# A change to a kernel

A Trainium2 kernel in raw Bass. Each change is traced through the code before it is run; then its result is given, and at the end why.

## The inputs

From the reference program:

~~~python
D_MODEL = 1024
BATCH = 1
SEQ = 256
DEPTH = 2
N_BRANCH = 4
BRANCH_W = 256
GM_GROUPS = 4
GM_CHUNK = 128
GM_GD = BRANCH_W // GM_GROUPS
POOL_WINDOWS = (2, 4, 8, 16)
POOL_GD = BRANCH_W // len(POOL_WINDOWS)
ATT_HEADS = 4
ATT_HD = BRANCH_W // ATT_HEADS
IDX_HEADS = 4
IDX_HD = 32
TOPK_MAX = 256
Q_BLOCK = 128
REL_BUCKETS = 32
REL_MAX_DIST = 128
CONV_K = 31
D_FF = 2816
EPS = 1e-6
IN_SIZES = (2 * BRANCH_W, BRANCH_W, BRANCH_W, BRANCH_W, BRANCH_W, IDX_HEADS * IDX_HD, IDX_HD, IDX_HEADS, 2 * BRANCH_W, N_BRANCH * D_MODEL)
IN_COLS = 2 * BRANCH_W + 4 * BRANCH_W + IDX_HEADS * IDX_HD + IDX_HD + IDX_HEADS + 2 * BRANCH_W + N_BRANCH * D_MODEL
HEAD_DIM = 64
ROPE_DIM = HEAD_DIM // 4
ROPE_THETA = 500000.0
NEG_INF = -1e30
RMS_EPS = 1e-6
NSA_HEADS = 4
NSA_CMP_LEN = 32
NSA_CMP_STRIDE = 16
NSA_CMP_HIDDEN = 128
NSA_SEL_LEN = 64
NSA_SEL_TOPK = 16
NSA_WINDOW = 512
NSA_FORCE_SCORE = 1e4
DIL_PATTERNS = ((128, 1), (512, 4), (2048, 16))
DIL_HEADS_PER_GROUP = 2
def setup_inputs(seed=0):
    out = dict(first_inputs(seed))
    for name, value in second_inputs(seed + 1).items():
        if name != "x":
            out[name + "_2"] = value
    return out
def setup_inputs(seed=0):
    import zlib
    import numpy as np
    out = dict(_drawn_inputs(seed))
    spreads = {}
    factors = {'gm_v_g': 3.156,
     'conv_b': 2.726,
     'conv_ln_b': 4.887,
     'ada_b_2': 5.201,
     'norm_g_2': 6.042,
     'nsa_cmp_pe_2': 8.0,
     'nsa_cmp_w1_2': 2.702,
     'fox_f_bias_2': 3.029}
    for name, (base, spread) in spreads.items():
        noise = np.random.default_rng([zlib.crc32(name.encode()), seed]).standard_normal(out[name].shape)
        drawn = base * np.exp(spread * noise) if base else spread * noise
        out[name] = jnp.asarray(drawn.astype(out[name].dtype))
    for name, factor in factors.items():
        out[name] = (out[name] * factor).astype(out[name].dtype)
    return out
~~~

## The kernel

This version passes the check below. Parts that the changes do not touch are left out, as marked.

~~~python
from contextlib import ExitStack
from dataclasses import dataclass
import numpy as np
import concourse.bass as bass
from concourse import mybir
F32 = mybir.dt.float32
F32R = mybir.dt.float32r
ALU = mybir.AluOpType
ACT = mybir.ActivationFunctionType
AX = mybir.AxisListType
P = 128
D = 1024
C = D // P
# ... lines 14 to 17 left out
RING = 3
UNITS = 33
SLOT = 2096
# ... lines 21 to 23 left out
POOL_TAPS = 13
CAUSAL = P + T
SPAN = ((0, P), (P, T))
V_GATE, V_U, U_GATE, POOL_U, Q_U, K_U, IDX_U, CONV_A, CONV_G, GATES1, BR1, OUT1 = 0, 1, 2, 3, 4, 5, 6, 7, 8, 9, 25, 29
COLS1 = [(256, 256), (1280, 256), (0, 256), (512, 256), (768, 256), (1024, 256), (1536, 164), (1700, 256), (1956, 256)]
COLS1 += [(2212 + 256 * i, 256) for i in range(16)]
DV_U, FV_U, NQ_U, KV_U, DQK_U, DVF_U, VG_U, FQK_U, W1_U, GATES2, BR2, OUT2 = 0, 1, 2, 3, 4, 7, 8, 9, 12, 14, 26, 29
# ... lines 31 to 99 left out
    def done(self, who, what):
        names = self.order.setdefault(who, {})
        assert (self.stage, what) not in names, (self.stage, what)
        names[self.stage, what] = len(names) + 1
        self.newest[who] = what, self.stage
        return 1
    def at(self, who, what, stage=None):
        return 1 if self.known is None else self.known[who][stage or self.stage, what]
# ... lines 108 to 113 left out
def program(nc, known, i, out):
    m = Counts(known)
    at, done = m.at, m.done
    with ExitStack() as ctx:
# ... lines 118 to 121 left out
        raw = sb("raw", [P, RING, SLOT])
# ... lines 123 to 127 left out
        T8 = sb("T8", [P, C, T])
# ... lines 129 to 162 left out
        G = place("block1", 32, T)
# ... lines 164 to 199 left out
        G2 = place("block2", 24, T)
# ... lines 201 to 243 left out
        ps = ctx.enter_context(nc.psum_tensor("ps", [P, 8, 512], F32))
        g_dram = nc.dram_tensor("bias_by_distance", [4, 512], F32, kind="Internal").ap()
        rows_dram = nc.dram_tensor("gain_rows", [DEPTH, 72, P], F32, kind="Internal").ap()
        raw_ready = [sem(f"raw_ready{k}") for k in range(RING)]
        hi_ready = sem("hi_ready")
        lo_ready = sem("lo_ready")
        unit_used = sem("unit_used")
# ... lines 251 to 263 left out
        pe_done, act_done, dve_done, pool_done = sem("pe_done"), sem("act_done"), sem("dve_done"), sem("pool_done")
# ... lines 265 to 280 left out
        def _(sp):
            def load(n, pieces):
                slot = n % RING
                if n >= RING:
                    sp.wait_ge(lo_ready, n - RING + 1)
                assert len(pieces) == 2
                for dst, src in pieces:
                    sp.dma_start(dst(slot), src).then_inc(raw_ready[slot], 16)
            def cols(slot, a, b, n):
                return raw[:, slot, 0:8 * n].rearrange("p (c n) -> p c n", n=n)[:, :, a:b]
            def gate_up(w, g, half):
                view = w.rearrange("(c p) n -> p c n", p=P)[:, 4 * half:4 * half + 4, :]
                return [(lambda s, k=k: raw[:, s, 0:2048].rearrange("p (c k n) -> p c k n", c=4, k=2)[:, :, k, :],
                         view[:, :, FF * k + T * g:FF * k + T * g + T]) for k in range(2)]
            def down(w, g):
                view = w.rearrange("(k p) n -> p k n", p=P)
                return [(lambda s, j=j: raw[:, s, D * j:D * j + D], view[:, 2 * g + j, :]) for j in range(2)]
            def halves(w, a, n):
                view = w.rearrange("(c p) n -> p c n", p=P)
                return [(lambda s, h=h: raw[:, s, 0:8 * n].rearrange("p (c n) -> p c n", n=n)[:, 4 * h:4 * h + 4, :],
                         view[:, 4 * h:4 * h + 4, a:a + n]) for h in range(2)]
            def out_part(w, j):
                view = w.rearrange("(c p) n -> p c n", p=P)
                return [(lambda s, h=h: raw[:, s, 1024 * h:1024 * h + 1024].rearrange("p (c n) -> p c n", n=512),
                         view[:, 4 * (j % 2) + 2 * h:4 * (j % 2) + 2 * h + 2, 512 * (j // 2):512 * (j // 2) + 512]) for h in range(2)]
            def rows(w, k):
                view = w.rearrange("(k p) n -> p k n", p=P)
                return [(lambda s, j=j: raw[:, s, 1024 * j:1024 * j + 1024], view[:, k + j, :]) for j in range(2)]
# ... lines 309 to 314 left out
            def mix1(s):
                l = s.l
                for u in range(UNITS):
                    if u < BR1:
                        load(s.base + u, halves(i["w_in"][l], *COLS1[u]))
                    elif u < OUT1:
                        load(s.base + u, rows(i["w_branch"][l, u - BR1], 0))
                    else:
                        load(s.base + u, out_part(i["w_out"][l], u - OUT1))
            def mix2(s):
                l = s.l
                for u in range(UNITS):
                    if u in (W1_U, W1_U + 1):
                        pieces = [(lambda s, kv=kv: raw[64 * kv:64 * kv + 64, s, 0:2048].rearrange("p (j n) -> p j n", n=P),
                                   i["nsa_cmp_w1_2"][l, kv, 1024 * (u - W1_U):1024 * (u - W1_U) + 1024, :]
                                   .rearrange("(j d) n -> d j n", d=64)) for kv in range(2)]
                    elif u < BR2:
                        parts = COLS2[u]
                        if len(parts) == 1:
                            pieces = halves(i["mix_w_in_2"][l], *parts[0])
                        else:
                            n = parts[0][1] + parts[1][1]
                            view = i["mix_w_in_2"][l].rearrange("(c p) n -> p c n", p=P)
                            pieces = []
                            for k, (a, w) in enumerate(parts):
                                o = 0 if k == 0 else parts[0][1]
                                pieces.append((lambda s, o=o, w=w, n=n: cols(s, o, o + w, n), view[:, :, a:a + w]))
# ... lines 342 to 351 stand in the diff
            m.stage = "setup"
            sp.dma_start(X[:, 0, :], i["x"][0, 0:P, :]).then_inc(x_in[0], 16)
            sp.dma_start(ident, i["ident"]).then_inc(ident_in, 16)
            sp.dma_start(X[:, 1, :], i["x"][0, P:T, :]).then_inc(x_in[1], 16)
# ... lines 356 to 369 left out
        def _(pool):
# ... lines 371 to 374 left out
            def inverse_root(what, dst, src):
                pool.wait_ge(dve_done, at("dve", what.replace("r", "v", 1)))
                nc.gpsimd.tensor_tensor(dst, src, neg_half[:, 0:src.shape[1]], ALU.pow).then_inc(pool_done, done("pool", what))
# ... lines 378 to 404 left out
            def load_vrow(block, l):
                def rows(dst, src):
                    pool.dma_start(dst, src).then_inc(vrow_in, 16)
                if block == 1:
                    for name, row in (("pool_scale", V1_PS), ("conv_b", V1_CB), ("conv_ln_g", V1_LG), ("conv_ln_b", V1_LB)):
                        rows(vrow[row:row + 2], i[name][l].rearrange("(c p) -> c p", p=P))
# ... lines 411 to 423 left out
            def scale_group(p_tile, g, slot):
# ... lines 425 to 429 left out
                last.then_inc(pool_done, done("pool", f"p {g}"))
            def conv_tail():
                pool.wait_ge(dve_done, at("dve", "convh"))
                for tap in range(31 - POOL_TAPS, 31):
                    first = tap == 31 - POOL_TAPS
                    w = spread(vec[:, V1_DW + 2 * tap:V1_DW + 2 * tap + 2], 2, T)
                    if tap > 32 - POOL_TAPS:
                        pool.wait_ge(pool_done, at("pool", f"tap {tap - 1}"))
                    nc.gpsimd.tensor_tensor(BT if first else REL, CH[:, :, tap:tap + T], w, ALU.mult)\
                        .then_inc(pool_done, done("pool", f"tap {tap}" if first else f"part {tap}"))
                    if not first:
                        pool.wait_ge(pool_done, at("pool", f"part {tap}"))
                        nc.gpsimd.tensor_tensor(BT, BT, REL, ALU.add).then_inc(pool_done, done("pool", f"tap {tap}"))
            def ffn(s):
# ... lines 444 to 449 left out
                if s.kind == "f1":
                    load_pre(s.index + 1)
                    if s.block == 1:
# ... lines 453 to 463 left out
                        nc.gpsimd.memset(CH[:, :, 0:30], 0.0).then_inc(pool_done, done("pool", "pads"))
                    else:
# ... lines 466 to 471 left out
                        nc.gpsimd.memset(KVC[:, T:T + 16], 0.0).then_inc(pool_done, done("pool", "pads"))
# ... lines 473 to 497 left out
                if rows_of(s) is not None:
                    l = rows_of(s)
                    pool.wait_ge(act_done, at("act", "gain rows"))
# ... lines 501 to 505 left out
            def mix(s):
                norm_tile(s.before, 1)
                m.stage = s.key
                for u in range(OUT1):
# ... lines 510 to 522 left out
                    if s.block == 1 and u in (BR1 + 1, BR1 + 2):
                        k = u - BR1
                        for b in range(4):
                            pair = slice(2 * b, 2 * b + 2)
                            pool.wait_ge(dve_done, at("dve", f"gated {k}" if b == 3 else f"gated {k} {b}"))
                            if k == 2:
# ... lines 529 to 541 stand in the diff
                load_pre(s.index + 1)
                load_shift(s.index + 1)
                following = STAGES[s.index + 1].key
                if following in ADA_BODIES:
# ... lines 546 to 548 left out
            nc.gpsimd.memset(eps, EPS).then_inc(pool_done, done("pool", "eps"))
            nc.gpsimd.memset(neg_half, -0.5).then_inc(pool_done, done("pool", "neg_half"))
            nc.gpsimd.memset(mean_w, 1.0 / 256).then_inc(pool_done, done("pool", "mean_w"))
# ... lines 552 to 557 left out
            pool.wait_ge(pool_done, at("pool", "neg_half"))
            norm_tile("setup", 0)
            m.stage = "setup"
            pool.wait_ge(act_done, at("act", "bias rows", "setup"))
# ... lines 562 to 569 left out
        def split_pieces(s, u, slot, dst):
            if s.kind == "m" and s.block == 1 and u == IDX_U:
                a, b = dst[:, slot, 0:8 * 260].rearrange("p (c n) -> p c n", n=260), raw[:, slot, 0:8 * 164].rearrange("p (c n) -> p c n", n=164)
# ... lines 573 to 580 left out
            return [(dst[:, slot, 0:n], raw[:, slot, 0:n])]
        @block_.scalar
        def _(act):
            def split_hi(s, u):
                n = s.base + u
                act.wait_ge(raw_ready[n % RING], 32 * (n // RING + 1))
                if n >= RING:
                    act.wait_ge(unit_used, n - RING + 1)
                for dst, src in split_pieces(s, u, n % RING, hi):
                    last = nc.scalar.activation(dst, src, ACT.Copy)
                last.then_inc(hi_ready, 1)
            def settle():
                act.wait_ge(act_done, at("act", *m.newest["act"]))
            def unit_out(s, u):
                act.wait_ge(unit_used, s.base + u + 1)
# ... lines 596 to 618 left out
            def normed(s, t):
                m.stage = s.key if s else "setup"
                scale = 32.0 if STAGES[s.index + 1 if s else 0].block == 1 else 1.0
                for a in range(2):
                    act.wait_ge(pe_done, at("pe", f"tn {t} {a}"))
                    turned = ps[:, 4 + 2 * t + a, :].rearrange("p (c k) -> p c k", c=4)
                    nc.scalar.activation(NH[:, 4 * a:4 * a + 4, tile_of(t)], turned, ACT.Copy, scale=scale).then_inc(act_done, done("act", f"nh {t} {a}"))
# ... lines 626 to 633 left out
                k = 2 * (g % 2)
                nc.scalar.activation(BH[:, k:k + 2, tile_of(t)], ps[:, 2 + t, 0:T].rearrange("p (a k) -> p a k", a=2), ACT.Copy)\
                    .then_inc(act_done, done("act", f"bh {g} {t}"))
            def ffn(s):
# ... lines 638 to 645 stand in the diff
                m.stage = s.key
                hidden(0, 0)
                if s.index == 0:
                    act.wait_ge(pe_done, at("pe", "TB"))
# ... lines 650 to 652 left out
                split_hi(s, 3)
                silu(s, 0, 1)
                split_hi(s, 4)
                hidden(0, 1)
                split_hi(s, 5)
# ... lines 658 to 660 left out
                split_hi(s, 6)
                hidden(1, 1)
                split_hi(s, 7)
                for g in range(2, NG - 1):
                    split_hi(s, unit_a(g + 1))
# ... lines 666 to 669 left out
                    if g == ROWS_BODY and rows_of(s) is not None:
                        act.wait_ge(pe_done, at("pe", "gain rows"))
                        nc.scalar.activation(vrow[0:72, :], ps[0:72, 3, 0:P], ACT.Copy).then_inc(act_done, done("act", "gain rows"))
# ... lines 673 to 675 left out
                    split_hi(s, unit_b(g + 1))
                    hidden(g, 1)
                    split_hi(s, unit_d(g))
                g = NG - 1
                split_hi(s, unit_d(g))
# ... lines 681 to 685 left out
                if s.index + 1 < len(STAGES):
                    new_squares(s, 0)
                    hidden(g, 1)
                    split_hi(STAGES[s.index + 1], 0)
                    normed(s, 0)
# ... lines 691 to 710 left out
            def evac1(s, u):
# ... lines 712 to 716 left out
                elif u == POOL_U:
                    act.wait_ge(pool_done, at("pool", "pads", m.stage[:2] + "f1"))
# ... lines 719 to 771 left out
            def evac2(s, u):
# ... lines 773 to 775 left out
                pair = bank.rearrange("p (a t) -> p a t", a=2)
# ... lines 777 to 800 left out
            def side2(s, work):
# ... lines 802 to 805 left out
                elif work == "ke":
                    act.wait_ge(dve_done, at("dve", "ke"))
                    act.wait_ge(pool_done, at("pool", "pads", m.stage[:2] + "f1"))
                    for kv in range(2):
                        rows = slice(64 * kv, 64 * kv + 64)
                        ins = nc.scalar.activation(KEH[rows, :, 16 * kv:16 * kv + 16], KE[rows].rearrange("p a t -> p (a t)")
# ... lines 812 to 850 left out
            def exps(block, works):
                for work in works:
# ... lines 853 to 856 left out
                        softmax_exp(P1, int(work[3:]), int(work[3:]))
                    else:
                        k = GROUPS2.index(work[3:])
                        softmax_exp(P2, k, k % 3)
# ... lines 861 to 868 stand in the diff
                p = STAGES[s.index - 1]
# ... lines 870 to 887 stand in the diff
                new_squares(s, 0)
                split_hi(STAGES[s.index + 1], 0)
                normed(s, 0)
            m.stage = "setup"
            new_squares(None, 0)
            split_hi(STAGES[0], 0)
# ... lines 894 to 896 left out
            act.wait_ge(pe_done, at("pe", "bias rows"))
            nc.scalar.activation(bias_rows[0:4], ps[0:4, 1, :], ACT.Copy).then_inc(act_done, done("act", "bias rows"))
            normed(None, 0)
# ... lines 900 to 905 left out
        def _(dve):
            def mine(what):
                dve.wait_ge(dve_done, at("dve", what))
# ... lines 909 to 912 left out
            def split_lo(s, u):
                n = s.base + u
                dve.wait_ge(hi_ready, n + 1)
                for (dst, src), (part, _) in zip(split_pieces(s, u, n % RING, lo), split_pieces(s, u, n % RING, hi)):
                    last = nc.vector.tensor_tensor(dst, src, part.bitcast(F32), ALU.subtract)
                last.then_inc(lo_ready, 1)
            def tile_out(s, t, h):
                if t == 1 and out_units(s)[h] is not None:
                    dve.wait_ge(unit_used, s.base + out_units(s)[h] + 1)
                else:
                    dve.wait_ge(pe_done, at("pe", f"out {t} {h}", s.key))
            def new_x(s, t):
# ... lines 925 to 940 left out
                if s.block == 1:
                    nc.vector.scalar_tensor_tensor(out=stat[:, t, 2:3], in0=stat[:, t, 0:1], scalar=D * EPS, in1=stat[:, t, 1:2],
                                                   op0=ALU.add, op1=ALU.add).then_inc(dve_done, done("dve", f"v1 {t}"))
                    dve.wait_ge(pool_done, at("pool", f"r1 {t}"))
                    mine(f"hg {t} 1")
                    nc.vector.scalar_tensor_tensor(out=X[:, t, :], in0=HN[:, t, :], scalar=stat[:, t, 3:4], in1=X[:, t, :],
                                                   op0=ALU.mult, op1=ALU.add).then_inc(dve_done, done("dve", f"x {t}"))
                else:
                    mine(f"hg {t} 1")
                    nc.vector.tensor_tensor(X[:, t, :], HN[:, t, :], X[:, t, :], ALU.add).then_inc(dve_done, done("dve", f"x {t}"))
            def mean_square_new(s, t):
                m.stage = s.key if s else "setup"
                dve.wait_ge(act_done, at("act", f"xsq {t}"))
                nc.vector.tensor_scalar(stat[:, t, 5:6], stat[:, t, 4:5], D * EPS, None, ALU.add).then_inc(dve_done, done("dve", f"v2 {t}"))
            def norm(s, t):
# ... lines 956 to 958 left out
                dve.wait_ge(pool_done, at("pool", f"r2 {t}"))
# ... lines 960 to 969 left out
                if shifted:
                    dve.wait_ge(shift_in, 16 * (k - STAGES_1 + 1))
                    for a, part in enumerate(parts):
                        mine(f"scaled {t} {a}")
                        nc.vector.tensor_tensor(HN[:, t, part], HN[:, t, part], row_shift[:, part], ALU.add).then_inc(dve_done, done("dve", f"n {t} {a}"))
# ... lines 975 to 1009 left out
            def layer_gains(l):
                dve.wait_ge(act_done, at("act", "vec"))
                nc.vector.tensor_tensor(modl, mods[:, 72 * l:72 * l + 72], vec[:, V2_B:V2_PE], ALU.add).then_inc(dve_done, done("dve", "modl"))
# ... lines 1013 to 1083 left out
            def inverse_root(name, v, plus, r, root, step):
# ... lines 1085 to 1087 left out
                nc.vector.scalar_tensor_tensor(out=step, in0=v, scalar=plus, in1=r, op0=ALU.add, op1=ALU.mult).then_inc(dve_done, done("dve", name + " vr"))
# ... lines 1089 to 1131 left out
            def side1(s, work):
                what, _, g = work.partition(" ")
                if work == "gm0":
# ... lines 1135 to 1138 left out
                    last.then_inc(dve_done, done("dve", "gm sum"))
                    mine("gm sum")
                    nc.vector.tensor_scalar(ms[:, 0:2], ms[:, 0:2], 1.0 / 256, EPS, ALU.mult, ALU.add).then_inc(dve_done, done("dve", "gm v"))
# ... lines 1142 to 1144 left out
                    dve.wait_ge(pool_done, at("pool", "gm r"))
# ... lines 1146 to 1159 left out
                elif work == "pool0":
# ... lines 1161 to 1167 left out
                    for k, W in enumerate((A, B)):
                        rows = slice(64 * k, 64 * k + 64)
# ... lines 1170 to 1175 left out
                elif what == "idx":
# ... lines 1177 to 1190 left out
                    nc.vector.tensor_tensor(WKf[:, o:o + w], SCf[:, o:o + w], causal[:, o:o + w], ALU.add).then_inc(dve_done, done("dve", f"scores {t}"))
                elif work == "convh":
                    dve.wait_ge(act_done, at("act", f"ev {CONV_G}"))
                    dve.wait_ge(pool_done, at("pool", "pads", m.stage[:2] + "f1"))
                    nc.vector.tensor_tensor(CH[:, :, 30:30 + T], CA, SG, ALU.mult).then_inc(dve_done, done("dve", "convh"))
                elif what == "top":
# ... lines 1197 to 1207 left out
                    if j == 7:
# ... lines 1209 to 1211 left out
                        nc.vector.tensor_tensor(SM, SM, causal, ALU.add).then_inc(dve_done, done("dve", "SM"))
                        mine("SM")
                elif what == "tap":
# ... lines 1215 to 1226 left out
                    if j == 7:
                        mine(f"tap {n - 1}")
                        dve.wait_ge(pool_done, at("pool", "tap 30"))
                        nc.vector.tensor_tensor(ACC, ACC, BT, ALU.add).then_inc(dve_done, done("dve", "conv"))
# ... lines 1231 to 1243 left out
            def side2(s, work):
# ... lines 1245 to 1261 left out
                elif work == "ke":
                    dve.wait_ge(pool_done, at("pool", "pads", m.stage[:2] + "f1"))
# ... lines 1264 to 1266 left out
                    for kv in range(2):
                        rows, cols_ = slice(64 * kv, 64 * kv + 64), slice(16 * kv, 16 * kv + 16)
# ... lines 1269 to 1271 left out
                elif work == "lf":
                    dve.wait_ge(act_done, at("act", f"ev {DVF_U}"))
                    nc.vector.tensor_tensor(LF[:, :, 0:6], FL[:, :, 0:6], spread(FB[:, 0:6], 1, 2), ALU.add).then_inc(dve_done, done("dve", "fx"))
                    dve.wait_ge(act_done, at("act", "fexp"))
                    nc.vector.tensor_scalar(LE[:, :, 0:6], LE[:, :, 0:6], 1.0, None, ALU.add).then_inc(dve_done, done("dve", "fexp1"))
# ... lines 1277 to 1285 left out
                elif work == "cqk":
# ... lines 1287 to 1301 left out
                    nc.vector.tensor_reduce(CN[:, 1, :], PC, AX.X, ALU.add).then_inc(dve_done, done("dve", "csum"))
# ... lines 1303 to 1311 left out
                elif what == "qk":
                    k = GROUPS2.index(g)
                    j = int(g[1])
                    if g[0] == "f":
                        if j == 0:
                            dve.wait_ge(act_done, at("act", "cs"))
                        for e in range(2):
                            for t, (o, w) in enumerate(SPAN):
                                h = 2 * j + e
                                last = nc.vector.scalar_tensor_tensor(out=FM[:, e, o:o + w], in0=CS[:, h, 0:w], scalar=CT[:, t, h:h + 1],
                                                                      in1=causal[:, o:o + w], op0=ALU.subtract, op1=ALU.add)
# ... lines 1323 to 1328 left out
            def factors(block, works):
                for work in works:
# ... lines 1331 to 1342 left out
                    elif g == "d2":
# ... lines 1344 to 1354 left out
                        nc.vector.tensor_tensor(D4[:, 1, :], DE[:, 1, 0:4], DE[:, 1, 4:8], ALU.add).then_inc(dve_done, done("dve", "dsum0"))
                        mine("dsum0")
                        nc.vector.tensor_tensor(D4[:, 1, :], D4[:, 1, :], DE[:, 1, 8:12], ALU.add).then_inc(dve_done, done("dve", "dsum"))
                        mine("dsum")
                        nc.vector.reciprocal(D4[:, 2, :], D4[:, 1, :]).then_inc(dve_done, done("dve", "drec"))
                        mine("drec")
# ... lines 1361 to 1396 stand in the diff
                    for work in side_work(s, u):
# ... lines 1398 to 1410 stand in the diff
                mean_square_new(s, 0)
                norm(s, 0)
                split_lo(STAGES[s.index + 1], 0)
# ... lines 1414 to 1418 left out
            split_lo(STAGES[0], 0)
# ... lines 1420 to 1423 left out
        def _(pe):
# ... lines 1425 to 1428 left out
            def three(dst, wh, wl, xh, xl, start, stop, weights_still=True, skip=False):
                pairs = ((wh, xh), (wh, xl), (wl, xh)) if weights_still else ((xh, wh), (xh, wl), (xl, wh))
                for k, (a, b) in enumerate(pairs):
                    last = nc.tensor.matmul(dst, a, b, start=start and k == 0, stop=stop and k == 2, skip_group_check=skip)
                return last
            def channels(dst, s, n, a, xh=NH, xl=NL):
                for c in range(C):
                    wh, wl = (v[:, s, n * c + a:n * c + a + P] for v in (hi, lo))
                    last = three(dst, wh, wl, xh[:, c, :], xl[:, c, :], c == 0, c == C - 1)
                return last
            def tokens(dst, s, n, a, w, t, chunks=range(C)):
                for c in chunks:
                    wh, wl = (v[:, s, n * c + a:n * c + a + w] for v in (hi, lo))
                    last = three(dst, NH[:, c, tile_of(t)], NL[:, c, tile_of(t)], wh, wl, c == 0, c == C - 1, True, skip=True)
# ... lines 1443 to 1451 left out
            def gate_up(u, half, g, t, chunks=range(4)):
                for c in chunks:
                    wh, wl = (v[:, u % RING, 512 * c:512 * c + 512] for v in (hi, lo))
                    k = 4 * half + c
                    last = three(ps[:, gu_bank(g, t), :], NH[:, k, tile_of(t)], NL[:, k, tile_of(t)], wh, wl, k == 0, k == C - 1, True, skip=True)
# ... lines 1457 to 1474 left out
            def ffn(s):
# ... lines 1476 to 1489 left out
                gate_up(0, 0, 0, 1).then_inc(unit_used, 1)
# ... lines 1491 to 1497 left out
                gate_up(1, 1, 0, 1).then_inc(unit_used, 1)
                if s.index == 0:
                    pe.wait_ge(act_done, at("act", "TB"))
                gate_up(2, 0, 1, 1).then_inc(unit_used, 1)
# ... lines 1502 to 1504 left out
                gate_up(3, 1, 1, 1).then_inc(unit_used, 1)
# ... lines 1506 to 1513 left out
                down(0, 1, 1).then_inc(unit_used, 1)
                for g in range(2, NG):
# ... lines 1516 to 1522 left out
                    last.then_inc(unit_used, 1)
                    ready(s, b)
                    gate_up(b, 1, g, 0).then_inc(pe_done, done("pe", f"gu {g}"))
                    if g < NG - 1:
                        gate_up(b, 1, g, 1).then_inc(unit_used, 1)
# ... lines 1528 to 1536 left out
                        down(g - 1, 1, 1).then_inc(unit_used, 1)
# ... lines 1538 to 1547 left out
                gate_up(unit_b(g), 1, g, 1).then_inc(unit_used, 1)
                down(g - 1, 1, 0)
                turn_hidden(g, 1)
                down(g - 1, 1, 1).then_inc(unit_used, 1)
# ... lines 1552 to 1555 left out
                down(g, 1, 1).then_inc(unit_used, 1)
            def extras(s, g):
# ... lines 1558 to 1569 left out
                if g == ROWS_BODY and rows_of(s) is not None:
                    pe.wait_ge(dve_done, at("dve", f"bl {g - 1} 1"))
                    pe.wait_ge(dve_done, at("dve", "gains"))
                    nc.tensor.transpose(ps[0:72, 3, 0:P], gains, ident).then_inc(pe_done, done("pe", "gain rows"))
            def extras_kept(s, g, t):
# ... lines 1575 to 1578 left out
                if t == 1 and g == ROWS_BODY and rows_of(s) is not None:
                    pe.wait_ge(act_done, at("act", "gain rows"))
            def scores(g, q, k, free):
                if free is not None:
                    pe.wait_ge(*free)
                for e in range(2):
                    rows = slice(64 * e, 64 * e + 64)
                    for t, (o, w) in enumerate(SPAN):
                        last = nc.tensor.matmul(ps[:, 3 + e, o:o + w], q[rows, P * t:P * t + P], k[rows, 0:w], start=True, stop=True)
                last.then_inc(pe_done, done("pe", f"qk {g}"))
            def turned(p_tile, g, slot, free):
                pe.wait_ge(pool_done, at("pool", f"p {g}"))
# ... lines 1591 to 1596 left out
            def values(g, v, first, last_one, free):
# ... lines 1598 to 1600 left out
                for e in range(2):
                    rows = slice(64 * e, 64 * e + 64)
                    nc.tensor.matmul(ps[rows, 7, 0:T], v(0, e), PT[:, e, 0:T], start=first, stop=False, skip_group_check=True)
                    last = nc.tensor.matmul(ps[rows, 7, P:T], v(1, e), PT[:, e, T:CAUSAL], start=False, stop=last_one, skip_group_check=True)
                last.then_inc(pe_done, done("pe", f"pv {g}"))
            def unit1(stage, u):
                s = u % RING
                ready(stage, u)
                bank = ps[:, u % 3, :]
                if 3 <= u < BR1:
# ... lines 1611 to 1616 left out
                elif u < BR1:
                    channels(bank[:, 0:T], s, T, 0)
                    last = channels(bank[:, T:2 * T], s, T, P)
                else:
                    if u == BR1:
# ... lines 1622 to 1633 stand in the diff
                        last = three(ps[:, base + k // 2, T * (k % 2):T * (k % 2) + T], hi[:, s, o + P * k:o + P * k + P],
                                     lo[:, s, o + P * k:o + P * k + P], BH[:, chunk, :], BL[:, chunk, :],
                                     first and j == 0 and k % 2 == 0, final and j == len(chunks) - 1, skip=True)
                    if k % 2 and final:
                        done_one = last
                        if k == C - 1:
                            done_one = nc.tensor.matmul(ps[0:1, base + 3, 0:1], zero[:, 0:1], zero[:, 0:1], start=False, stop=True,
                                                        skip_group_check=True)
                        done_one.then_inc(pe_done, done("pe", f"br {n} {k // 2}"))
                return last
            def side1(s, work):
# ... lines 1645 to 1657 left out
                elif work == "pool1":
                    pe.wait_ge(dve_done, at("dve", "pd"))
                    take_wait()
                    for k in range(4):
                        rows = slice(64 * (k % 2), 64 * (k % 2) + 64)
                        last = nc.tensor.matmul(ps[rows, 3, T * (k // 2):T * (k // 2) + T], PW[rows, k // 2, :], PD[rows, k // 2, :],
                                                start=True, stop=True)
                    last.then_inc(pe_done, done("pe", "pw"))
                elif what == "idx":
# ... lines 1667 to 1669 left out
                    for h in range(4):
                        rows = slice(32 * h, 32 * h + 32)
                        last = nc.tensor.matmul(ps[:, 3 + h, 0:w], QKI[rows, 0, P * t:P * t + P], QKI[rows, 1, 0:w], start=True, stop=True,
# ... lines 1673 to 1694 left out
            def unit2(stage, u):
                s = u % RING
                ready(stage, u)
                bank = ps[:, u % 3, :]
                if 3 <= u < BR2:
# ... lines 1700 to 1714 left out
                elif u < BR2:
                    channels(bank[:, 0:T], s, T, 0)
                    last = channels(bank[:, T:2 * T], s, T, P)
                elif u == BR2:
                    pe.wait_ge(dve_done, at("dve", "bl 5"))
# ... lines 1720 to 1729 stand in the diff
                if work[:4] == "rope":
                    u = int(work[4:])
                    pe.wait_ge(act_done, at("act", f"ev {u}"))
                    if u != ROPED[0]:
# ... lines 1734 to 1762 left out
                elif work == "cqk":
                    pe.wait_ge(act_done, at("act", "w2"))
                    for e in range(2):
                        rows = slice(64 * e, 64 * e + 64)
                        for j in range(2):
                            for t in range(2):
                                o = 384 + 16 * (2 * j + t)
                                last = nc.tensor.matmul(ps[:, 3 + e, o:o + 16], NQ[rows, j, P * t:P * t + P], KC2[rows, :], start=True, stop=True)
# ... lines 1771 to 1804 left out
            def out_part(u, t, chunks=range(4)):
                j = u - OUT1
                for c in chunks:
                    k = 4 * (j % 2) + c
                    wh, wl = (v[:, u % RING, 512 * c:512 * c + 512] for v in (hi, lo))
                    last = three(out_bank(t, j // 2), NH[:, k, tile_of(t)], NL[:, k, tile_of(t)], wh, wl, k == 0, k == C - 1, True, skip=True)
                return last
            def mix(s):
                p = s.before
                def tokens_of(u, t, chunks=range(C)):
                    return tokens(ps[:, u, T * t:T * t + T], u, T, 0, T, t, chunks)
# ... lines 1816 to 1827 left out
                tokens_of(0, 1, range(4, 8)).then_inc(unit_used, 1)
                tokens_of(1, 1).then_inc(unit_used, 1)
                pe.wait_ge(small_in, small_target(s.block, s.l))
                for u in range(2, OUT1):
                    (unit1 if s.block == 1 else unit2)(s, u)
                    for work in side_work(s, u):
                        (side1 if s.block == 1 else side2)(s, work)
                o = OUT1
                ready(s, o)
                pe.wait_ge(dve_done, at("dve", "yl 1"))
                out_part(o, 0)
                if s.block == 2:
                    pe.wait_ge(dve_done, at("dve", "gated 2 2"))
                out_part(o, 1).then_inc(unit_used, 1)
                ready(s, o + 1)
                pe.wait_ge(dve_done, at("dve", "yl 3"))
                out_part(o + 1, 0).then_inc(pe_done, done("pe", "out 0 0"))
                ready(s, o + 2)
                out_part(o + 2, 0)
                ready(s, o + 3)
                out_part(o + 3, 0).then_inc(pe_done, done("pe", "out 0 1"))
                out_part(o + 1, 1).then_inc(unit_used, 1)
                out_part(o + 2, 1).then_inc(unit_used, 1)
                out_part(o + 3, 1, range(0, 2))
                turn_normed(s.key, 0)
                out_part(o + 3, 1, range(2, 4)).then_inc(unit_used, 1)
# ... lines 1854 to 1857 left out
            nc.tensor.matmul(ps[0:4, 1, :], WI.rearrange("p a b -> p (a b)")[0:32, 0:4], onehot[0:32], start=True, stop=True)\
                .then_inc(pe_done, done("pe", "bias rows"))
            turn_normed("setup", 0)
            m.stage = "setup"
            pe.wait_ge(act_done, at("act", "bias rows"))
            pe.wait_ge(dve_done, at("dve", "zero"))
            pe.wait_ge(pool_done, at("pool", "mean_w"))
# ... lines 1865 to 1900 left out
    both = np.concatenate([half, half], 1)
# ... lines 1902 to 1926 left out
~~~

## The check

Each version is built for the chip and then run in the instruction-level simulator with its race detector on. The run must end, and the outputs must be finite and agree with the reference within bounds. A version can fail by a data race, a semaphore race, a deadlock, NaN or inf, wrong values, a read of memory that it has not written, or a refusal by the build. The simulator fills memory that was never written with NaN and refuses most reads of bytes that still belong to an earlier tile.

## Change 1, to the kernel above

~~~diff
--- before.py
+++ after.py
@@ -342,10 +342,10 @@
                     elif u == BR2:
                         pieces = rows(i["br_w_nsa_2"][l], 0)
                     elif u == BR2 + 1:
-                        pieces = rows(i["br_w_fox_2"][l], 0)
+                        pieces = [(lambda s: raw[:, s, 0:1024], i["br_w_fox_2"][l, 0:128, :]),
+                                  (lambda s: raw[:, s, 1024:2048], i["br_w_dil_2"][l])]
                     elif u == BR2 + 2:
-                        pieces = [(lambda s: raw[:, s, 0:1024], i["br_w_fox_2"][l, 256:384, :]),
-                                  (lambda s: raw[:, s, 1024:2048], i["br_w_dil_2"][l])]
+                        pieces = rows(i["br_w_fox_2"][l], 1)
                     else:
                         pieces = out_part(i["mix_w_out_2"][l], u - OUT2)
                     load(s.base + u, pieces)
@@ -529,13 +529,13 @@
                                 pool.wait_ge(pool_done, at("pool", f"sum 1 {b}"))
                             nc.gpsimd.tensor_tensor(T8[:, pair, :], (G if k == 1 else T8)[:, pair, :], G[:, 8 * k + 2 * b:8 * k + 2 * b + 2, :],
                                                     ALU.add).then_inc(pool_done, done("pool", f"sum {k} {b}"))
-                    if s.block == 2 and u == BR2 + 2:
+                    if s.block == 2 and u == BR2 + 1:
                         for b in range(4):
                             pair = slice(2 * b, 2 * b + 2)
-                            pool.wait_ge(dve_done, at("dve", "gated 1" if b == 3 else f"gated 1 {b}"))
-                            nc.gpsimd.tensor_tensor(T8[:, pair, :], G2[:, pair, :], G2[:, 16 + 2 * b:18 + 2 * b, :],
+                            pool.wait_ge(dve_done, at("dve", "gated 2" if b == 3 else f"gated 2 {b}"))
+                            nc.gpsimd.tensor_tensor(T8[:, pair, :], G2[:, pair, :], G2[:, 8 + 2 * b:10 + 2 * b, :],
                                                     ALU.add).then_inc(pool_done, done("pool", f"sum 1 {b}"))
-                    if u == BR1 + (1 if s.block == 1 else 3):
+                    if u == BR1 + (1 if s.block == 1 else 2):
                         pool.wait_ge(pool_done, at("pool", "sum 1 3"))
                         load_post(s)
                 pool.wait_ge(dve_done, at("dve", "yl 3"))
@@ -638,8 +638,8 @@
                 p = STAGES[s.index - 1] if s.index else None
                 split_hi(s, 1)
                 out_squares(p, 1)
+                split_hi(s, 2)
                 new_squares(p, 1)
-                split_hi(s, 2)
                 m.stage = s.key
                 silu(s, 0, 0)
                 normed(p, 1)
@@ -861,8 +861,8 @@
                         if work == "qk d2":
                             act.wait_ge(dve_done, at("dve", "dmax"))
                             nc.scalar.activation(DE[:, 0, :], DE[:, 0, :], ACT.Exp).then_inc(act_done, done("act", "dexp"))
-            def gated_parts():
-                for b in range(4):
+            def gated_parts(pairs):
+                for b in pairs:
                     act.wait_ge(dve_done, at("dve", f"y {b}"))
                     nc.scalar.activation(NH[:, 2 * b:2 * b + 2, :], T8[:, 2 * b:2 * b + 2, :], ACT.Copy).then_inc(act_done, done("act", f"yh {b}"))
             def mix(s):
@@ -870,18 +870,20 @@
                 split_hi(s, 1)
                 out_squares(p, 1)
                 new_squares(p, 1)
+                normed(p, 1)
                 split_hi(s, 2)
-                normed(p, 1)
                 m.stage = s.key
                 for u in range(OUT1):
                     if u:
+                        if u == OUT1 - 1:
+                            gated_parts(range(0, 2))
                         split_hi(s, u + 2)
                         exps(s.block, side_work(s, u - 1))
                     (evac1 if s.block == 1 else evac2)(s, u)
                     for work in side_work(s, u):
                         settle()
                         (side1 if s.block == 1 else side2)(s, work)
-                gated_parts()
+                gated_parts(range(2, 4))
                 split_hi(s, OUT1 + 2)
                 split_hi(s, OUT1 + 3)
                 out_squares(s, 0)
@@ -1361,36 +1363,39 @@
                         for n in range(3):
                             nc.vector.tensor_tensor(FAC[:, n, :], DE[:, 0, 4 * n:4 * n + 4], D4[:, 2, :], ALU.mult)\
                                 .then_inc(dve_done, done("dve", f"factor {n}"))
-            def gated(gates, n, last, sum_before):
-                def rest(b):
+            def gated(gates, n, pairs=range(4)):
+                for b in pairs:
+                    dve.wait_ge(pe_done, at("pe", f"br {n} {b}"))
+                    v = gates[:, 2 * b:2 * b + 2, :].rearrange("p a t -> p (a t)")
+                    nc.vector.tensor_tensor(v, v, ps[:, 4 * (1 - n % 2) + b, :], ALU.mult).then_inc(dve_done, done("dve", f"gated {n}" if b == 3 else f"gated {n} {b}"))
+            def merged(gates, n, sum_before, pairs):
+                for b in pairs:
+                    gated(gates, n, (b,))
+                    mine(f"gated {n}" if b == 3 else f"gated {n} {b}")
+                    dve.wait_ge(pool_done, at("pool", f"{sum_before} {b}"))
+                    y = T8[:, 2 * b:2 * b + 2, :]
+                    nc.vector.tensor_tensor(y, y, gates[:, 2 * b:2 * b + 2, :], ALU.add).then_inc(dve_done, done("dve", f"y {b}"))
+                for b in pairs:
                     dve.wait_ge(act_done, at("act", f"yh {b}"))
                     nc.vector.tensor_tensor(NL[:, 2 * b:2 * b + 2, :], T8[:, 2 * b:2 * b + 2, :], NH[:, 2 * b:2 * b + 2, :].bitcast(F32),
                                             ALU.subtract).then_inc(dve_done, done("dve", f"yl {b}"))
-                for b in range(4):
-                    dve.wait_ge(pe_done, at("pe", f"br {n} {b}"))
-                    v = gates[:, 2 * b:2 * b + 2, :].rearrange("p a t -> p (a t)")
-                    nc.vector.tensor_tensor(v, v, ps[:, 4 * (1 - n % 2) + b, :], ALU.mult).then_inc(dve_done, done("dve", f"gated {n}" if b == 3 else f"gated {n} {b}"))
-                    if last:
-                        mine(f"gated {n}" if b == 3 else f"gated {n} {b}")
-                        dve.wait_ge(pool_done, at("pool", f"{sum_before} {b}"))
-                        y = T8[:, 2 * b:2 * b + 2, :]
-                        nc.vector.tensor_tensor(y, y, gates[:, 2 * b:2 * b + 2, :], ALU.add).then_inc(dve_done, done("dve", f"y {b}"))
-                        if b:
-                            rest(b - 1)
-                        if b == 3:
-                            rest(3)
             def mix(s):
                 p = STAGES[s.index - 1]
                 split_lo(s, 1)
                 new_x(p, 1)
-                split_lo(s, 2)
                 mean_square_new(p, 1)
                 norm(p, 1)
                 normed_rest(p, 1)
+                split_lo(s, 2)
                 m.stage = s.key
                 for u in range(OUT1):
-                    if s.block == 2 and u == BR2 + 2:
-                        gated(G2[:, 16:24, :], 1, False, None)
+                    if u == OUT1 - 1:
+                        if s.block == 1:
+                            gated(G[:, 16:24, :], 2, range(0, 2))
+                            merged(G[:, 24:32, :], 3, "sum 2", range(0, 2))
+                            gated(G[:, 16:24, :], 2, range(2, 4))
+                        else:
+                            merged(G2[:, 16:24, :], 1, "sum 1", range(0, 2))
                     if u:
                         split_lo(s, u + 2)
                         factors(s.block, side_work(s, u - 1))
@@ -1398,13 +1403,18 @@
                         if work[:3] not in ("top", "tap"):
                             settle()
                         (side1 if s.block == 1 else side2)(s, work)
-                    if s.block == 1 and u >= BR1:
+                    if s.block == 1 and u in (BR1, BR1 + 1):
                         k = u - BR1
-                        gated(G[:, 8 * k:8 * k + 8, :], k, k == 3, "sum 2")
+                        gated(G[:, 8 * k:8 * k + 8, :], k)
                     if s.block == 2 and u == BR2:
-                        gated(G2[:, 0:8, :], 0, False, None)
-                    if s.block == 2 and u == BR2 + 2:
-                        gated(G2[:, 8:16, :], 2, True, "sum 1")
+                        gated(G2[:, 0:8, :], 0)
+                    if s.block == 2 and u == BR2 + 1:
+                        gated(G2[:, 8:16, :], 2)
+                    if u == OUT1 - 1:
+                        if s.block == 1:
+                            merged(G[:, 24:32, :], 3, "sum 2", range(2, 4))
+                        else:
+                            merged(G2[:, 16:24, :], 1, "sum 1", range(2, 4))
                 split_lo(s, OUT1 + 2)
                 split_lo(s, OUT1 + 3)
                 new_x(s, 0)
@@ -1622,12 +1632,20 @@
                         pe.wait_ge(dve_done, at("dve", "bl 5"))
                     if u == BR1 + 1:
                         pe.wait_ge(act_done, at("act", f"ev {BR1 - 1}"))
-                    branch_unit(s, u - BR1, [(0, 2 * (u - BR1)), (1024, 2 * (u - BR1) + 1)], True, True).then_inc(unit_used, 1)
+                    k = u - BR1
+                    if k < 2:
+                        branch_unit(s, k, [(0, 2 * k), (1024, 2 * k + 1)], True, True).then_inc(unit_used, 1)
+                    elif k == 3:
+                        ahead = (u - 1) % RING
+                        branch_unit(ahead, 2, [(0, 4), (1024, 5)], True, True, range(0, 2))
+                        branch_unit(s, 3, [(0, 6), (1024, 7)], True, True, range(0, 2))
+                        branch_unit(ahead, 2, [(0, 4), (1024, 5)], True, True, range(2, 4)).then_inc(unit_used, 1)
+                        branch_unit(s, 3, [(0, 6), (1024, 7)], True, True, range(2, 4)).then_inc(unit_used, 1)
                     return
                 last.then_inc(unit_used, 1)
-            def branch_unit(s, n, chunks, first, final):
+            def branch_unit(s, n, chunks, first, final, pairs=range(4)):
                 base = 4 * (1 - n % 2)
-                for k in range(C):
+                for k in range(2 * pairs[0], 2 * pairs[-1] + 2):
                     if k % 2 == 0 and first and n >= 2:
                         pe.wait_ge(dve_done, at("dve", f"gated {n - 2}" if k == 6 else f"gated {n - 2} {k // 2}"))
                     for j, (o, chunk) in enumerate(chunks):
@@ -1720,10 +1738,10 @@
                     last = branch_unit(s, 0, [(0, 0), (1024, 1)], True, True)
                 elif u == BR2 + 1:
                     pe.wait_ge(act_done, at("act", f"ev {BR2 - 1}"))
-                    last = branch_unit(s, 1, [(0, 3), (1024, 4)], True, False)
+                    branch_unit(s, 1, [(0, 3)], True, False)
+                    last = branch_unit(s, 2, [(1024, 2)], True, True)
                 else:
-                    branch_unit(s, 1, [(0, 5)], False, True)
-                    last = branch_unit(s, 2, [(1024, 2)], True, True)
+                    last = branch_unit(s, 1, [(0, 4), (1024, 5)], False, True)
                 last.then_inc(unit_used, 1)
             def side2(s, work):
                 what, _, g = work.partition(" ")
~~~

### Trace

1. The hunks in order.
 - Loads: block 2 units BR2+1 and BR2+2 swap which rows of the fox and dil weights enter `raw`.
 - Pool: block 2 sums move to BR2+1, waiting on `gated 2`; `load_post` moves with them.
 - ACT: `split_hi(s, 2)` moves in `ffn` and in `mix`; `gated_parts` takes `pairs` and runs half at u = OUT1-1.
 - DVE: `gated` loses its last mode, `merged` is new, `split_lo(s, 2)` moves, and the calls are rearranged by halves.
 - PE: block 1 units BR1+2 and BR1+3 are interleaved by halves of banks 4-7 (n=2) and 0-3 (n=3); `branch_unit` takes `pairs`; block 2's n=1 and n=2 are redistributed.

2. Do block 2 weights still meet their chunks? Unit 27 puts fox rows 0:128 at 0 and dil at 1024. The PE uses `[(0, 3)]` for n=1 and `[(1024, 2)]` for n=2. Unit 28 is `rows(..., 1)`, which is row blocks 1 and 2, used as `[(0, 4), (1024, 5)]`. The old pairing was fox with chunks 3, 4, 5 and dil with 2, so it matches. Two pieces remain per load. All of BH/BL is covered by the wait on `bl 5` at BR2.

3. Accumulation. For n=1, even k carries start in unit 27; unit 28 passes first=False and adds. The n=2 group uses base 4, so it does not touch banks 0-3. Within a bank, k even clears the bits and k odd overwrites where they are clear, which is how the Trainium skill's PSUM page describes `first_mm`. Each pair has its own bank, so splitting at pair 2 breaks no group.

4. Increments of `branch_unit`. With `pairs=range(0, 2)`, k runs 0..3; k=1 and k=3 increment `br n 0` and `br n 1`, and the returned matmul gets no second one. With `range(2, 4)`, k=7 leaves `br n 3` to the dummy matmul and returns the matmul for `unit_used`. In block 1, unit 27 increments nothing at its own turn, and at u=28 two increments follow in order, 27 then 28. The count agrees.

5. Does the ring stall at block 1, u=28? `split_hi` of 29 (ACT, u=27) needs unit 26 used, which it is. `split_lo` of 28 runs at DVE u=26, so `ready(28)` is met. The PE runs n=2 pairs 0-1 after `gated 0` and n=3 pairs 0-1 after `gated 1`, both complete at DVE u=25 and 26. DVE then does `gated 2 0`, `gated 2 1`; Pool does `sum 2 0`, `sum 2 1`; `merged` makes y 0, y 1; ACT's `gated_parts(range(0, 2))` precedes `split_hi` of 30, so yh 0 and yh 1 arrive. Slot 27 % 3 is not refilled until unit 27 is used. No cycle closes.

6. Block 2, u=28: `merged(..., 1, "sum 1", range(0, 2))` needs `br 1 0`, available because unit 28 was split at u=26, and `sum 1 0`, which Pool issues after `gated 2 0` from DVE u=27. ACT supplies yh 0 before its next split. No cycle here either.

7. The moved `split_hi(s, 2)` in `ffn` needs the previous stage's last unit used, as `out_squares(p, 1)` nearly does already. In `mix`, it moves behind `normed(p, 1)`; whether the PE needs unit 2 before turning tile 1 rests on lines 1816-1827, left out. The printed loop takes unit 2 only from `range(2, OUT1)`, after `tokens_of(1, 1)`. `split_lo(s, 2)` after `normed_rest` follows the same order.

8. What did the removed `gated` order for others? Old block 1 finished all of `gated 2` at u=27, before any `gated 3`; and `rest(1)` ran after y 2. So `yl 1` implied every read of banks 4-7 by n=2. New DVE order at u=28 is: `gated 2 0`, `gated 2 1`, `gated 3 0`, y 0, `gated 3 1`, y 1, yl 0, `yl 1`, and only then `gated(G[:, 16:24, :], 2, range(2, 4))`, reading banks 6 and 7.

9. Who relies on that? The PE at o=29: `pe.wait_ge(dve_done, at("dve", "yl 1"))`, `out_part(o, 0)`, then `if s.block == 2:` waits for `gated 2 2`, then `out_part(o, 1).then_inc(unit_used, 1)`. In block 1 nothing is waited between. `out_part(o, 1)` writes `out_bank(1, 0)`. Its definition is left out, so is the bank one of 6 and 7?

10. Printed lines bear on it. `normed` reads tile t's turned data from `ps[:, 4 + 2 * t + a, :]`, so `turn_normed(s.key, 0)` fills banks 4 and 5 between two parts of `out_part(o + 3, 1, ...)`, while tile 1's sums are open or not yet read; tile 1 is therefore not in 4 or 5. The next mix writes tokens into banks 0 and 1, and the FFN reads turned hidden values from `ps[:, 2 + t, 0:T]`, against outputs that stay open over all groups. The block 2 wait on `gated 2 2` names the reader of bank 4+2 = 6. All of this gives `out_bank(1, 0)` = 6, or at least one of 6 and 7.

11. Could another wait order the PE behind `gated 2 2` in block 1? `ready(s, o)` is `split_lo` of 29, at DVE u=27, earlier. The n=3 pairs 2 and 3 wait for `gated 1 2` and `gated 1` only. `split_lo` of 30, which does follow `gated 2`, is needed at `ready(s, o + 1)`, later than `out_part(o, 1)`. `yl 3` is also later. Nothing closes it.

12. So in block 1 the PE's first matmul with start into bank 6 and the DVE multiply reading `ps[:, 6, :]` are unordered. `out_part(o, 0)`, 12 matmuls of 512 columns, gives time but no order. In block 2 `gated 2` is complete at u=27, so the kept wait now guards the case that no longer needs it. `out_part(o, 0)` on bank 4 is covered, since `gated 2 0` precedes `yl 1`.

13. Forecast: no deadlock or bad value is found in the printed order. The leading fault is the unordered PE write and DVE read of a PSUM bank in block 1's output projection, which a race detector should report whatever the timing. The doubt left is the unprinted `out_bank`.

Verdict before the run: it fails with a data race (chance of passing: 17 in 100).

### Result

The version failed with a data race.

~~~text
PsumBankConflict: PSUM bank conflict (core 0): PE WRITE(ps) and the earlier DVE READ(ps) both use PSUM bank 6, partitions 0-31, and nothing orders them: the earlier instruction is DVE instruction #370 and engine PE is only synchronized with DVE instructions through #369.
Prior Instruction I-5474 : DVE TensorTensor wait:S[pe_done]>=81 out=[dt.float32@arena_set+8251:[[21700, 128], [1, 512]]] in=[dt.float32@arena_set+8251:[[21700, 128], [1, 512]], dt.float32@ps_set+3072:[[4096, 128], [1, 512]]] op=AluOpType.mult  update:S[dve_done]++1
Current Instruction I-11358 :  PE Matmult out=[dt.float32@ps_set+3072:[[4096, 128], [1, 512]]] in=[dt.float32r@hi_set+4192:[[6288, 128], [1, 512]], dt.float32r@NH_set+128:[[2048, 128], [1, 128]]] start_tensor_calc=True stop_tensor_calc=False tile_size=(128, 128) tile_position=(0, 0) 
~~~

## Trying a fix

Steps 8 to 12 found this. PE's output start 3072 is bank 6; DVE #370, with the same start, is block 1's `gated 2 2`, and #369 is `yl 1`. The wait guarded by `if s.block == 2:` must also run in block 1, just before `out_part(o, 1)`.

~~~diff
--- before.py
+++ after.py
@@ -1855,6 +1855,5 @@
                 pe.wait_ge(dve_done, at("dve", "yl 1"))
                 out_part(o, 0)
-                if s.block == 2:
-                    pe.wait_ge(dve_done, at("dve", "gated 2 2"))
+                pe.wait_ge(dve_done, at("dve", "gated 2 2"))
                 out_part(o, 1).then_inc(unit_used, 1)
                 ready(s, o + 1)
~~~

The wait orders `out_part(o, 1)` behind the last bank 6 read in both blocks. It cannot close a cycle: `gated 2 2` needs `br 2 2`, which the PE issues in unit 28. Bank 7 is covered by `yl 3`, which follows `gated 2`. In block 2 the wait is already met. The remaining risk is `load_post`, which in block 2 now runs before `gated 1` ends and whose destination is left out. Chance of passing: 85 in 100.

The patched version passed the check.

The run confirms, in the simulator and not on a chip, that the extra wait clears the conflict without a deadlock. It cures the fault: `out_part(o, 1)` in block 1 gives up its overlap with `gated 2 2`. The PE issues `br 2 2` in unit 28 only in block 1; in block 2 it issues it in unit 27, so there too no cycle closes. In block 2 the wait adds no order, since `yl 1` already follows `gated 2 2`. The forecast's bank 7 guessed at the left-out `out_bank`. The moved `load_post` passed, though no run tested it alone.

## Why change 1 failed

The rule is in the message, and the Trainium skill's PSUM page agrees: a TensorE write and a VectorE read in one bank and quadrant at once collide, giving status 1004 and wrong reads. On a chip the read could come back wrong whenever the two overlap. Before the change, block 1 finished `gated 2` at u = 27, ahead of every `yl`, so the wait on `yl 1` protected the bank.

The trace in hindsight. The forecast was right. Steps 8 to 11 decided it: they named the read, the write, the bank and the wait that covers block 2 only.

Step 12 has one false phrase: "the case that no longer needs it". Block 2 did not need that wait before the change either. The old loop ran `gated 2 2`, then y 2, then `rest(1)`, so `yl 1` already followed the read.

Step 10 inferred the unprinted `out_bank`; the message settles bank 6. Step 7 leaned on left-out lines, with "nearly does already" a guess. The patched version keeps those moves and the new order, so its pass bears out that no deadlock or out-of-bounds value follows in the simulator.

To carry over. When a change reorders one engine's reads of PSUM banks around the signal another engine waits for, list which reads still come before that signal in every branch of the code, and check that a wait kept under a condition still sits on the branch that needs it.
